# A change to a kernel

A Trainium2 kernel in raw Bass for eight cores. Each change is traced through the code before it is run; then its result is given, and at the end why.

## The inputs

From the reference program:

~~~python
D_MODEL = 1024
BATCH = 1
SEQ = 1024
DEPTH = 1
N_MEM = 256
MEM_HEADS = 4
MEM_HEAD_DIM = D_MODEL // MEM_HEADS
HEAD_DIM = 64
SWA_HEADS = D_MODEL // HEAD_DIM
SWA_KV_HEADS = 4
WINDOW = 128
BLOCK = 128
REL_BUCKETS = 32
REL_MAX_DIST = 128
CONV_WIDTH = D_MODEL
CONV_K = 3
D_FF = 2816
EPS = 1e-6
NEG_INF = -1e30
POS_PAD = 1 << 30
Q_WIDTH = SWA_HEADS * HEAD_DIM
KV_WIDTH = SWA_KV_HEADS * HEAD_DIM
IN_WIDTHS = (Q_WIDTH, KV_WIDTH, KV_WIDTH, CONV_WIDTH, CONV_WIDTH, CONV_WIDTH, D_MODEL, D_MODEL)
IN_WIDTH = Q_WIDTH + 2 * KV_WIDTH + 3 * CONV_WIDTH + 2 * D_MODEL
kernel_name = "hybrid_gated_swa_shortconv_macaron"
_drawn_inputs = setup_inputs
def setup_inputs(seed: int = 0) -> dict:
    key = jax.random.key(seed)
    ks = jax.random.split(key, 24)
    f32 = jnp.float32
    def dense(k, shape, fan_in):
        return jax.random.normal(k, shape, f32) * (fan_in ** -0.5)
    def gain(k, shape):
        return 1.0 + 0.05 * jax.random.normal(k, shape, f32)
    L = DEPTH
    x = jax.random.normal(ks[0], (BATCH, SEQ, D_MODEL), f32)
    mem = jax.random.normal(ks[1], (BATCH, N_MEM, D_MODEL), f32)
    offsets = jax.random.randint(ks[2], (BATCH, 1), 0, 1024, dtype=jnp.int32)
    positions = offsets + jnp.arange(SEQ, dtype=jnp.int32)[None, :]
    return {
        "x": x,
        "mem": mem,
        "positions": positions,
        "rel_bias": 0.5 * jax.random.normal(ks[3], (REL_BUCKETS, SWA_HEADS), f32),
        "ffn1_norm": gain(ks[4], (L, D_MODEL)),
        "ffn1_w_gu": dense(ks[5], (L, D_MODEL, 2 * D_FF), D_MODEL),
        "ffn1_w_down": dense(ks[6], (L, D_FF, D_MODEL), D_FF),
        "mix_norm": gain(ks[7], (L, D_MODEL)),
        "w_in": dense(ks[8], (L, D_MODEL, IN_WIDTH), D_MODEL),
        "sinks": 0.5 * jax.random.normal(ks[9], (L, SWA_HEADS), f32),
        "conv_w": dense(ks[10], (L, CONV_K, CONV_WIDTH), CONV_K),
        "w_out": dense(ks[11], (L, D_MODEL, D_MODEL), D_MODEL),
        "xattn_norm": gain(ks[12], (L, D_MODEL)),
        "mem_norm": gain(ks[13], (L, D_MODEL)),
        "xattn_wq": dense(ks[14], (L, D_MODEL, D_MODEL), D_MODEL),
        "xattn_wkv": dense(ks[15], (L, D_MODEL, 2 * D_MODEL), D_MODEL),
        "xattn_wo": dense(ks[16], (L, D_MODEL, D_MODEL), D_MODEL),
        "ffn2_norm": gain(ks[17], (L, D_MODEL)),
        "ffn2_w_gu": dense(ks[18], (L, D_MODEL, 2 * D_FF), D_MODEL),
        "ffn2_w_down": dense(ks[19], (L, D_FF, D_MODEL), D_FF),
        "final_norm": gain(ks[20], (D_MODEL,)),
    }
def setup_inputs(seed=0):
    import zlib
    import numpy as np
    out = dict(_drawn_inputs(seed))
    spreads = {}
    factors = {'sinks': 8.0, 'xattn_norm': 8.0, 'mem_norm': 8.0, 'ffn2_norm': 3.254}
    for name, (base, spread) in spreads.items():
        noise = np.random.default_rng([zlib.crc32(name.encode()), seed]).standard_normal(out[name].shape)
        drawn = base * np.exp(spread * noise) if base else spread * noise
        out[name] = __import__('jax').numpy.asarray(drawn.astype(out[name].dtype))
    for name, factor in factors.items():
        out[name] = (out[name] * factor).astype(out[name].dtype)
    return out
~~~

## The kernel

This version passes the check below. Parts that the changes do not touch are left out, as marked.

~~~python
from contextlib import ExitStack
import numpy as np
import concourse.bass as bass
from concourse import mybir
F32, F32R, BF16, I32 = mybir.dt.float32, mybir.dt.float32r, mybir.dt.bfloat16, mybir.dt.int32
ALU, ACT, AX = mybir.AluOpType, mybir.ActivationFunctionType, mybir.AxisListType
CORES = 8
P = 128
D, S, F, M = 1024, 1024, 2816, 256
HALF = 512
DT, MT = D // P, M // P
HEADS, KVH, HD = 16, 4, 64
GROUP = HEADS // KVH
PAIRS = HEADS // 2
MEM_HEADS, MHD = 4, 256
BUCKETS, MAX_DIST, WINDOW = 32, 128, 128
EPS, MASKED = 1e-6, 1e30
POS_PAD, POS_HIGH = 1 << 30, 1 << 16
KEYS = 2 * P
TAPS = 3
CONV_TOK = P + TAPS - 1
BLOCK = 1024
FC = 256
CHUNKS = F // FC
BIAS_ROUNDS = 8
# ... lines 26 to 32 stand in the diff
            yield ("gu", n, c), 4
            if c >= 2:
                yield ("down", n, c - 2), 2
        yield ("down", n, CHUNKS - 2), 2
        yield ("down", n, CHUNKS - 1), 2
    yield from ffn(0)
    for j in range(3):
        yield ("mk", j), 1
    yield ("kv",), 4
    for c in range(2):
        yield ("q", c), 4
    for i in range(DT):
        yield ("cu", i), 2
    for name in ("b0", "b1", "ga0", "gc0", "ga1", "gc1"):
        yield (name,), 4
    for j in range(3, 6):
        yield ("mk", j), 1
    for c in range(2):
        yield ("wo", c), 4
    for j in range(6, 8):
        yield ("mk", j), 1
    for c in range(2):
        yield ("xq", c), 4
    for c in range(2):
        yield ("mv", c), 4
    for c in range(2):
        yield ("xo", c), 4
    yield from ffn(1)
FIRST, END = {}, {}
BLOCKS = 0
for _step, _n in stream():
    FIRST[_step] = BLOCKS
# ... lines 65 to 71 stand in the diff
SCORE_SLOT = (1, 2, 4, 5, 7, 8, 10, 11)
TURN_SLOT = tuple(s + 2 for s in SCORE_SLOT)
VALUE_SLOT = tuple(s + 3 for s in SCORE_SLOT)
CONV_TURN_SLOT = 14
GATES = ("b0", "b1", "ga0", "gc0", "ga1", "gc1")
GATE_BANK = {name: 4 + n % 3 for n, name in enumerate(GATES)}
MK_BANK = (6, 7, 6, 7, 6, 7, 6, 7)
GAIN_MEM = 4
AHEAD_PAIRS = [FIRST[("down", 1, c)] // 2 for c in (1, 4, 7)]
AHEAD_AT = [FIRST[("mv", 0)] + n for n in (10, 14, 18)]
RING = [m for m in range(BLOCKS // 2) if m not in AHEAD_PAIRS]
def slot_end(i):
    return END[("cu", i)] if i < DT else FIRST[("b0",)] + 2 * (i - DT + 1)
MEM_AFTER = FIRST[("gu", 0, MEM_AT - 2)]
def hs(h):
# ... lines 87 to 93 stand in the diff
        def sem(name):
            return ctx.enter_context(nc.semaphore(name))
        def overlay(*groups):
            size = lambda g: sum(int(np.prod(s[1:])) * (2 if d == BF16 else 4) for _, s, d in g)
            found, biggest = [], max(groups, key=size)
            for g in groups:
                if g is not biggest:
                    with ExitStack() as inner:
                        found += [inner.enter_context(nc.sbuf_tensor(*t)) for t in g]
            found += [ctx.enter_context(nc.sbuf_tensor(*t)) for t in biggest]
            byname = {t.name: t for t in found}
            return [byname[n] for g in groups for n, _, _ in g]
        raw = sb("raw", [P, RAW, BLOCK])
        wsp = sb("wsp", [P, SPLIT, 2, BLOCK], F32R)
        xs = sb("xs", [P, 2, D])
        hT = sb("hT", [P, 2, DT, 2 * P], F32R)
        memhT, gfin, result = overlay([("memhT", [P, 2, DT, M], F32R)],
                                      [("gfin", [P, D], F32), ("result", [P, D], F32)])
        kmT, ipos, ihigh, ilow, fhigh, flow, dhigh, dlow, wrap, mask = overlay(
            [("kmT", [P, 2, DT, M], F32R)],
# ... lines 114 to 117 left out
        (sil, act, actT, early, memx, memtok, hot, inrange,
         qtok, att, qT, pt, kz, vv, cv, ktok, gc, rbc, cuw, cuv, ahead_pad, ahead) = overlay(
            [("sil", [P, 2, 2, FC], F32), ("act", [P, 2, 2, FC], F32), ("actT", [P, 2, 2, 2 * FC], F32R),
             ("early", [P, DT, 2 * P], F32), ("memx", [P, DT, M], F32), ("memtok", [P, MT, D], F32),
             ("hot", [P, KPR, P], F32R), ("inrange", [P, KPR * P], F32)],
            [("qtok", [P, D], F32), ("att", [P, 2, HALF], F32), ("qT", [P, 2, DT, P], F32R),
             ("pt", [P, 2, 2, 4 * P], F32R),
             ("kz", [P, 2, 2, 2, KEYS], F32R), ("vv", [P, 2, 2, KVH * HD], F32R), ("cv", [P, DT, P], F32),
             ("ktok", [P, 2, KVH * HD], F32), ("gc", [P, HALF], F32),
             ("rbc", [P, 2 * P], F32), ("cuw", [P, 2, 2, CONV_TOK], F32), ("cuv", [P, 2, CONV_TOK], F32)],
            [("ahead_pad", [P, 2 * D + 2 * DT * P + 16 * P], F32), ("ahead", [P, 2 * len(AHEAD_PAIRS), BLOCK], F32)])
        junk = sb("junk", [P, D], BF16)
        held = sb("held", [P, CONST_COLS])
        ident = sb("ident", [P, P])
        ones = sb("ones", [P, P])
# ... lines 133 to 136 left out
        rstd = sb("rstd", [P, 6, 2])
        qscale = sb("qscale", [P, 2])
        nmx = sb("nmx", [P, HEADS])
        rsum = sb("rsum", [P, HEADS])
        rden = sb("rden", [P, HEADS])
        cnmx = sb("cnmx", [P, MEM_HEADS])
        crsum = sb("crsum", [P, MEM_HEADS])
        crden = sb("crden", [P, MEM_HEADS])
        bank = [ctx.enter_context(nc.psum_tensor(f"bank{n}", [P, HALF], F32))[:, :] for n in range(8)]
        rel_dram = nc.dram_tensor("rel_dram", (KEYS, P), F32)
# ... lines 147 to 159 stand in the diff
        made_consts, eps_made, tab_ready = sem("made_consts"), sem("eps_made"), sem("tab_ready")
        tab_high = sem("tab_high")
        rooted, rstd_made = sem("rooted"), sem("rstd_made")
        squared = sem("squared")
        qscale_made = sem("qscale_made")
        diag_made, rbc_mm, rbc_made = sem("diag_made"), sem("rbc_mm"), sem("rbc_made")
        h_high, h_low = sem("h_high"), sem("h_low")
        x_added, x_turned = sem("x_added"), sem("x_turned")
        silu_done, act_made, act_turned = sem("silu_done"), sem("act_made"), sem("act_turned")
        actT_high, actT_low, half_summed = sem("actT_high"), sem("actT_low"), sem("half_summed")
# ... lines 170 to 196 left out
        rep = early[:, :, :].rearrange("p (a b) t -> p a (b t)", a=2)
# ... lines 198 to 205 left out
        def come(n):
            if n // 2 in AHEAD_PAIRS:
                return ahead[:, 2 * AHEAD_PAIRS.index(n // 2) + n % 2, :]
            return raw[:, (2 * RING.index(n // 2) + n % 2) % RAW, :]
# ... lines 210 to 212 left out
            return (0, 1) if f == 0 else (1,)
        def per_tile(f, c, i):
            return 2 * c + i + 1 if f == 0 else 2 * CHUNKS + c + 1
        def chunk(f, c):
            return CHUNKS * f + c + 1
        def gu_bank(f, c, i):
            if f == 0:
                return bank[i] if c == 1 else bank[4 + i]
            return bank[6 + c % 2]
        def acc_bank(f, i, half):
# ... lines 223 to 228 stand in the diff
        def channel(norm, kt):
            return DT * norm + kt + 1
        def values_of(s):
            return (bank[7][:, :].rearrange("p (j g part d) -> p part j g d", j=2, g=2, part=2),
                    att[:, s // 2, :].rearrange("p (g j d) -> p j g d", g=2, j=GROUP)[:, s % 2 * 2:s % 2 * 2 + 2])
        def cu_bank(n):
            return bank[(6, 4, 5)[n % 3]]
        def x_bank(p):
            return bank[(4, 5, 2, 3)[p]]
        def tok_cols(norm):
            return slice(0, 2 * P) if norm < 2 else slice(P, 2 * P)
        block = ctx.enter_context(nc.Block())
        @block.sync
        def _(sp):
            def fetch(k):
                if k >= RAW // 2:
                    sp.wait_ge(*lows(2 * RING[k - RAW // 2] + 1))
                slot = 2 * k % RAW
                sp.dma_start(raw[:, slot:slot + 2, :].rearrange("p a n -> p (a n)"), weights[RING[k], :, :]
                             ).then_inc(raw_in[k % (RAW // 2)], 16)
            def fetch_ahead(k):
                sp.wait_ge(block_done, END[("mk", 5)])
                sp.dma_start(ahead[:, 2 * k:2 * k + 2, :].rearrange("p a n -> p (a n)"), weights[AHEAD_PAIRS[k], :, :]
                             ).then_inc(ahead_in[k], 16)
            def distances(r):
                if r == 0:
                    sp.wait_ge(rel_out, 16)
                    sp.wait_ge(h_low, DT)
                if r >= 2:
                    sp.wait_ge(hot_made, r - 1)
                for g in range(4):
# ... lines 260 to 273 stand in the diff
            for k, m in list(enumerate(RING))[HALVED // 2:]:
                if m == FIRST[("gu", 0, 3)] // 2:
                    sp.wait_ge(rel_made, 1)
                    sp.dma_start(bass.AP(rel_dram, 0, [[P, P], [P * P, 2], [1, P]]),
                                 dhigh[:, 0:2 * P].rearrange("p (a q) -> p a q", a=2)).then_inc(rel_out, 16)
# ... lines 279 to 286 stand in the diff
                    sp.wait_ge(block_done, END[("mv", 1)])
                    sp.dma_start(gfin[:, :], bass.AP(final_gain.tensor, 0, [[0, P], [1, D]])).then_inc(gfin_in, 16)
            sp.wait_ge(scaled_out[0], 1)
            sp.dma_start(out[:, hs(0)], result[:, hs(0)]).then_inc(out_done, 16)
            sp.wait_ge(out_done, 32)
        @block.gpsimd
        def _(pool):
            pool.memset(ident[:, :], 0.0).then_inc(made_consts, 1)
            pool.memset(ones[:, :], 1.0).then_inc(made_consts, 1)
            pool.wait_ge(made_consts, 2)
            pool.affine_select(out=ident[:, :], in_=ident[:, :], compare_op=ALU.not_equal, fill=1.0,
                               base=0, pattern=[[-1, P]], channel_multiplier=1).then_inc(made_consts, 1)
            pool.wait_ge(high_made, 2)
            pool.dma_start(ipos[:, :], places).then_inc(pos_in, 16)
            pool.wait_ge(high_made, MEM_AFTER)
            pool.dma_start(memtok[:, :, :], mem).then_inc(mem_in, 16)
            pool.dma_start(memx[:, :, :], memT).then_inc(mem_in, 16)
            pool.wait_ge(const_in, 16)
# ... lines 305 to 310 left out
            for i in range(DT):
# ... lines 312 to 327 left out
            pool.wait_ge(gfin_in, 16)
            pool.wait_ge(x_added, ADDED[3] + 1)
            pool.tensor_tensor(result[:, hs(0)], xs[:, 1, hs(0)], gfin[:, hs(0)], ALU.mult).then_inc(gained[0], 1)
        @block.tensor
        def _(pe):
# ... lines 333 to 336 left out
            def parts(n, a, b):
                return [wsp[:, n % SPLIT, part, a:b] for part in range(2)]
            def both(src, kt, cols):
                return [src[:, part, kt, cols] for part in range(2)]
            def rows(step, blocks, outs, tokens, source, norm=None):
                for b in blocks:
                    n = FIRST[step] + b
                    if n >= HALVED:
                        pe.wait_ge(*lows(n))
                    for k in range(2):
                        kt = 2 * b + k
                        if n < HALVED:
                            pe.wait_ge(*((half_low, n + 1), lows(n))[k])
                        if norm is not None:
                            pe.wait_ge(h_low, channel(norm, kt))
                        for o, cols in zip(outs, tokens):
                            ins = three(o, both(source, kt, cols), parts(n, k * HALF, (k + 1) * HALF),
                                        kt == 0, kt == DT - 1)
                    ins.then_inc(block_done, 1)
            def columns(n, o, source, cols):
                pe.wait_ge(*lows(n))
                for kt in range(DT):
                    ins = three(o, parts(n, kt * P, (kt + 1) * P), both(source, kt, cols), kt == 0, kt == DT - 1)
                ins.then_inc(block_done, 1)
            def conv_columns(n, o):
                pe.wait_ge(*lows(FIRST[("cu", 0)] + n))
                conv_tokens = slice(2 * P - CONV_TOK, 2 * P)
                for kt in range(DT):
                    w_high, w_low = parts(FIRST[("cu", 0)] + n, kt * P, (kt + 1) * P)
# ... lines 366 to 371 stand in the diff
                    pe.wait_ge(act_made, per_tile(f, c - 1 - (c == 2), 1))
# ... lines 373 to 378 stand in the diff
                        after_first_block()
            def turn_act(f, c):
                tiles = tiles_of(f)
                W = len(tiles) * P
                pe.wait_ge(act_made, per_tile(f, c, len(tiles) - 1))
                if c >= 1:
                    pe.wait_ge(actT_low, chunk(f, c) - 1)
                if f == 0 and c == MEM_AT:
                    pe.wait_ge(rbc_made, 1)
                for k in range(2):
                    for i in range(len(tiles)):
                        ins = pe.transpose(turn_bank(f)[:, k * W + i * P:k * W + (i + 1) * P],
                                           act[:, c % 2, i, k * P:(k + 1) * P], ident[:, :])
                ins.then_inc(act_turned, 1)
            def down(f, c):
                tiles = tiles_of(f)
                W = len(tiles) * P
                pe.wait_ge(actT_low, chunk(f, c))
                def product(k, half):
                    n = FIRST[("down", f, c)] + k
                    pe.wait_ge(*lows(n))
                    for i in range(len(tiles)):
                        ins = three(acc_bank(f, i, half),
                                    [actT[:, c % 2, part, k * W + i * P:k * W + (i + 1) * P] for part in range(2)],
                                    parts(n, half * HALF, (half + 1) * HALF), c == 0 and k == 0,
                                    c == CHUNKS - 1 and k == 1)
                    return ins
# ... lines 406 to 414 left out
            def bias_round(r, s):
# ... lines 416 to 420 left out
                for k in range(KPR // 2):
                    ins = pe.matmul(bank[7][:, k * 8 * HEADS:(k + 1) * 8 * HEADS], hot[:, s * KPR // 2 + k, :],
                                    tabs[:, :, :].rearrange("p a n -> p (a n)"), start=True, stop=True)
                ins.then_inc(bias_mm, 1)
            def spread(use, o):
                pe.wait_ge(diag_made, 2 * use + 2)
                for t in range(2):
                    ins = pe.matmul(o[:, tok(t)], ones[:, :], diag[:, t, :], start=True, stop=True)
                ins.then_inc(rbc_mm, 1)
            def turn_x(stage, p, o):
                tiles = (0, 1) if stage == 1 else (1,)
                W = len(tiles) * P
                for k in range(2):
                    for i, t in enumerate(tiles):
                        kt = 2 * p + k
                        ins = pe.transpose(o[:, k * W + i * P:k * W + (i + 1) * P], xs[:, t, kt * P:(kt + 1) * P],
                                           ident[:, :])
                ins.then_inc(x_turned, 1)
            def memory_keys(j):
                if j >= 2:
                    pe.wait_ge(mk_low, j - 1)
                columns(FIRST[("mk", j)], bank[MK_BANK[j]][:, 0:M], memhT, slice(0, M))
# ... lines 443 to 450 stand in the diff
                    if with_bias:
                        bias_round(c - 3, 0)
                    if c >= 2:
                        down(f, c - 2)
                    if with_bias:
                        bias_round(c - 3, 1)
                    if f == 0 and c == MEM_AT:
                        pe.wait_ge(actT_low, chunk(0, c - 1))
                        spread(0, turn_bank(0))
                turn_act(f, CHUNKS - 1)
                down(f, CHUNKS - 2)
# ... lines 462 to 468 stand in the diff
            for p in range(4):
                pe.wait_ge(x_added, ADDED[1] - 2 + 2 * (p // 2))
                if p >= 2:
                    pe.wait_ge(h_low, channel(1, 2 * (p - 2) + 1))
                turn_x(1, p, bank[4 + p % 2])
                if p == 1:
                    pe.wait_ge(bias_made, 2 * BIAS_ROUNDS)
                    memory_keys(1)
            memory_keys(2)
            rows(("kv",), range(4), [bank[0], bank[1]], [tok(0), tok(1)], hT, norm=1)
# ... lines 479 to 482 left out
            for pr in range(2):
                for t in range(2):
                    ins = pe.transpose(bank[4][:, pr * KEYS + t * P:pr * KEYS + (t + 1) * P],
                                       ktok[:, t, pr * P:(pr + 1) * P], ident[:, :])
            ins.then_inc(k_turned, 1)
            rows(("q", 1), range(4), [bank[3]], [tok(1)], hT)
            def turn_q(c, o):
                pe.wait_ge(q_made, c + 1)
                for k in range(4):
                    ins = pe.transpose(o[:, k * P:(k + 1) * P], qtok[:, (4 * c + k) * P:(4 * c + k + 1) * P], ident[:, :])
                ins.then_inc(q_turned, 1)
            turn_q(0, bank[5])
            def scores(j):
# ... lines 496 to 503 left out
                three(bank[j % 2][:, :], both(qT, j, slice(0, P)),
                      [kz[:, part, j // 4, :, :].rearrange("p g k -> p (g k)") for part in range(2)],
                      True, True).then_inc(qk_done, 1)
            def turn_weights(j):
# ... lines 508 to 510 left out
                for g in range(2):
                    for t in range(2):
                        ins = pe.transpose(bank[2 + j % 2][:, (2 * g + t) * P:(2 * g + t + 1) * P],
                                           bias[:, pair_head(j, g), tok(t)], ident[:, :])
                ins.then_inc(p_turned, 1)
            def values(j):
# ... lines 517 to 519 left out
                elif j % 2 == 0:
                    pe.wait_ge(values_summed, j // 2)
                for g in range(2):
                    kvh = pair_head(j, g) // GROUP
                    at = (2 * (j % 2) + g) * 2 * HD
                    for t in range(2):
                        p_high, p_low = (pt[:, j % 2, part, (2 * g + t) * P:(2 * g + t + 1) * P] for part in range(2))
                        v_cols = slice(kvh * HD, (kvh + 1) * HD)
                        pe.matmul(bank[7][:, at:at + 2 * HD], p_high, vv[:, :, t, v_cols], start=t == 0, stop=False)
                        ins = pe.matmul(bank[7][:, at:at + HD], p_low, vv[:, 0, t, v_cols], start=False, stop=t == 1)
                ins.then_inc(pv_done, 1)
            for i in range(SLOTS):
                if i < DT:
                    for n in (2 * i, 2 * i + 1):
                        if n == 0:
                            pe.wait_ge(mk_low, 3)
                        elif n == 1:
                            pe.wait_ge(kz_low, 2)
                        elif n == 2:
# ... lines 539 to 542 left out
                else:
                    name, blocks = GATES[(i - DT) // 2], range(2 * (i % 2), 2 * (i % 2) + 2)
                    gate = (i - DT) // 2
                    if i % 2 == 0 and gate < 3:
                        pe.wait_ge(cu_summed, 2 * DT - 2 + gate)
                    elif i % 2 == 0:
# ... lines 549 to 553 left out
                if i in SCORE_SLOT:
                    scores(SCORE_SLOT.index(i))
                if i in TURN_SLOT:
                    turn_weights(TURN_SLOT.index(i))
                if i in VALUE_SLOT:
                    values(VALUE_SLOT.index(i))
                if i == CONV_TURN_SLOT:
                    pe.wait_ge(scored, PAIRS)
                    for e in range(2):
                        pe.wait_ge(conv_made, 4 * e + 4)
                        for k in range(4):
                            ins = pe.transpose(bank[e][:, k * P:(k + 1) * P], cv[:, 4 * e + k, :], ident[:, :])
                        ins.then_inc(conv_turned, 1)
            def turn_merged(e):
                pe.wait_ge(merged, e + 1)
                for k in range(4):
                    ins = pe.transpose(bank[2 + e][:, k * P:(k + 1) * P], att[:, e, k * P:(k + 1) * P], ident[:, :])
                ins.then_inc(m_turned, 1)
# ... lines 572 to 579 left out
            for c in range(2):
                n0 = FIRST[("wo", c)]
                pe.wait_ge(bconv, 2)
                for b in range(4):
                    if c == 0 and b % 2 == 0:
                        pe.wait_ge(mT_low, b // 2 + 1)
                    rows(("wo", c), (b,), [bank[c]], [slice(0, P)], qT)
# ... lines 587 to 594 left out
            def turn_xq(c):
                pe.wait_ge(xq_made, c + 1)
                for k in range(4):
                    ins = pe.transpose(bank[2 + c][:, k * P:(k + 1) * P], qtok[:, (4 * c + k) * P:(4 * c + k + 1) * P],
                                       ident[:, :])
                ins.then_inc(xq_turned, 1)
            def cross_scores(pr):
# ... lines 602 to 604 left out
                for h in (2 * pr, 2 * pr + 1):
                    for k in range(2):
                        ins = three(bank[pr][:, h % 2 * M:(h % 2 + 1) * M], both(qT, 2 * h + k, slice(0, P)),
                                    both(kmT, 2 * h + k, slice(0, M)), k == 0, k == 1)
                ins.then_inc(xqk_done, 1)
            def turn_cross(pr):
                for h in (2 * pr, 2 * pr + 1):
                    pe.wait_ge(xnormed, h + 1)
                    for m in range(MT):
                        at = (h % 2 * MT + m) * P
                        ins = pe.transpose(bank[2 + pr][:, at:at + P], sx[:, h, m * P:(m + 1) * P], ident[:, :])
                ins.then_inc(xp_turned, 1)
            def cross_values(pr):
                pe.wait_ge(xpt_low, pr + 1)
                pe.wait_ge(mv_low, 2 * pr + 2)
                for h in (2 * pr, 2 * pr + 1):
                    for d in range(2):
                        at = (h % 2 * 2 + d) * P
                        for m in range(MT):
                            ins = three(bank[6 + pr][:, at:at + P],
                                        [vm[:, part, m, (2 * h + d) * P:(2 * h + d + 1) * P] for part in range(2)],
                                        [px[:, pr, part, (h % 2 * MT + m) * P:(h % 2 * MT + m + 1) * P]
                                         for part in range(2)], m == 0, m == 1)
                ins.then_inc(xpv_done, 1)
            turn_xq(0)
            v_rows = lambda c, blocks: rows(("mv", c), blocks, [bank[6 - 2 * c], bank[7 - 2 * c]],
                                            [slice(0, P), slice(P, 2 * P)], memhT)
# ... lines 632 to 637 left out
            pe.wait_ge(h_low, channel(2, DT - 1))
# ... lines 639 to 650 left out
            for c in range(2):
                for b in range(4):
# ... lines 653 to 657 left out
                    rows(("xo", c), (b,), [bank[c]], [slice(0, P)], hT)
            ffn(1, lambda: turn_half(1))
        @block.scalar
        def _(e):
            emitted = 0
            def keep(upto):
                nonlocal emitted
                for n in range(emitted, min(upto, BLOCKS)):
                    if n // 2 in AHEAD_PAIRS:
                        e.wait_ge(ahead_in[AHEAD_PAIRS.index(n // 2)], 16)
                    else:
                        turn, slot = divmod(RING.index(n // 2), RAW // 2)
                        e.wait_ge(raw_in[slot], 16 * (turn + (2 * slot >= HALVED)))
# ... lines 671 to 677 left out
            def high(norm, kt, source):
                e.activation(hT[:, 0, kt, tok_cols(norm)], source, ACT.Copy, scale=gn[:, norm, kt:kt + 1]
                             ).then_inc(h_high, 1)
# ... lines 681 to 688 left out
                             bias=epst[:, 0:1], scale=1.0 / D).then_inc(rooted, 1)
            def high_turned(stage, p, o):
                W = 2 * P if stage == 1 else P
                e.wait_ge(x_turned, 4 * (stage - 1) + p + 1)
                for k in range(2):
                    high(stage, 2 * p + k, o[:, k * W:(k + 1) * W])
            def mk_evac(j):
                after(END[("mk", j)])
                e.activation(kmT[:, 0, j, :], bank[MK_BANK[j]][:, 0:M], ACT.Copy).then_inc(mk_high, 1)
            e.dma_start(held[:, :], consts).then_inc(const_in, 16)
            e.wait_ge(made_consts, 2)
            e.activation(junk[:, 0:1], ones[:, 0:1], ACT.Copy)
# ... lines 701 to 709 stand in the diff
                    e.wait_ge(first_in[n], 16)
# ... lines 711 to 717 stand in the diff
                def actT_high_of(c):
                    e.wait_ge(act_turned, chunk(f, c))
                    e.activation(actT[:, c % 2, 0, 0:len(tiles) * 2 * P], turn_bank(f)[:, 0:len(tiles) * 2 * P], ACT.Copy
                                 ).then_inc(actT_high, 1)
                for c in range(CHUNKS):
                    after(END[("gu", f, c)])
                    if c == 0:
                        e.wait_ge(rstd_made, 1 if f == 0 else 5)
                    for i, t in enumerate(tiles):
                        e.activation(sil[:, c % 2, i, :], gu_bank(f, c, i)[:, 0:FC], ACT.Silu,
# ... lines 728 to 730 left out
                    if f == 0 and c == MEM_AT:
                        e.wait_ge(mem_in, 32)
                        square_root((0, 1), 4, memtok, 2)
                    if f == 0 and c == MEM_AT + 2:
                        e.wait_ge(mem_scaled, DT)
# ... lines 736 to 748 left out
            square_root((0, 1), 1, xs, 4)
# ... lines 750 to 769 left out
            for g in range(2):
                own = slice(g * HD, (g + 1) * HD)
# ... lines 772 to 775 left out
            def exponents(j):
                e.wait_ge(maxed, j + 1)
                for g in range(2):
                    h = pair_head(j, g)
                    ins = e.activation(bias[:, h, :], bias[:, h, :], ACT.Exp, bias=nmx[:, h:h + 1],
                                       accum_out=rsum[:, h:h + 1])
                ins.then_inc(exp_done, 1)
# ... lines 783 to 803 left out
            for i in range(SLOTS):
                if i < DT:
                    after(slot_end(i) - 1)
                    conv_high(2 * i)
                if i - 1 in VALUE_SLOT[1::2]:
                    value_high(VALUE_SLOT[1::2].index(i - 1))
                keep(slot_end(i) + SPLIT - 2)
                if i - 1 in SCORE_SLOT:
                    exponents(SCORE_SLOT.index(i - 1))
                after(slot_end(i))
                if i < DT:
# ... lines 815 to 817 left out
                if i in TURN_SLOT:
                    pt_high_of(TURN_SLOT.index(i))
                if 1 <= i <= DT:
# ... lines 821 to 823 left out
                if i >= DT and i % 2 == 1:
                    gate_evac(GATES[(i - DT) // 2])
# ... lines 826 to 841 left out
            square_root((1,), 2, xs, 6)
# ... lines 843 to 884 left out
            square_root((1,), 3, xs, 7)
            ffn(1)
            for half in range(2):
                e.wait_ge(x_added, ADDED[3] + half + 1)
                e.wait_ge(squared, 8 + half)
                e.activation(junk[:, hs(half)], xs[:, 1, hs(half)], ACT.Square, accum_out=ss[:, half:half + 1]
# ... lines 891 to 900 left out
        def _(e):
# ... lines 902 to 912 left out
            def low(norm, kt, source):
                e.wait_ge(h_high, channel(norm, kt))
                cols = tok_cols(norm)
                e.scalar_tensor_tensor(out=hT[:, 1, kt, cols], in0=source, scalar=gn[:, norm, kt:kt + 1],
                                       in1=hT[:, 0, kt, cols].bitcast(F32), op0=ALU.mult, op1=ALU.subtract
                                       ).then_inc(h_low, 1)
            def reciprocal(row, tiles, n):
                e.wait_ge(rooted, n)
                part = rstd[:, row, tiles[0]:tiles[-1] + 1]
                e.reciprocal(part, part).then_inc(rstd_made, 1)
                e.wait_ge(rstd_made, n)
            def diagonal(row):
                for t in range(2):
                    e.tensor_scalar(diag[:, t, :], ident[:, :], rstd[:, row, t:t + 1], 1.0, ALU.mult, ALU.mult
                                    ).then_inc(diag_made, 1)
            def low_turned(stage, p, o):
                W = 2 * P if stage == 1 else P
                e.wait_ge(h_high, channel(stage, 2 * p + 1))
                for k in range(2):
                    low(stage, 2 * p + k, o[:, k * W:(k + 1) * W])
            def minus(dst, source, high):
                return e.tensor_tensor(dst, source, high.bitcast(F32), ALU.subtract)
            def add_residual(stage, half, scale):
                tiles = (0, 1) if stage == 0 else (1,)
                for i, t in enumerate(tiles):
                    e.scalar_tensor_tensor(out=xs[:, t, hs(half)], in0=residual_bank(stage, i, half)[:, :], scalar=scale,
                                           in1=xs[:, t, hs(half)], op0=ALU.mult, op1=ALU.add).then_inc(x_added, 1)
            def mk_evac(j):
                keep(END[("mk", j)] + SPLIT - 2)
                e.wait_ge(mk_high, j + 1)
                minus(kmT[:, 1, j, :], bank[MK_BANK[j]][:, 0:M], kmT[:, 0, j, :]).then_inc(mk_low, 1)
# ... lines 944 to 950 stand in the diff
            emitted = HALVED
            keep(SPLIT)
            def look_at_positions():
                steps = 0
                def step(*made):
                    nonlocal steps
                    for ins in made:
                        ins.then_inc(pos_step, 1)
                    steps += len(made)
                    e.wait_ge(pos_step, steps)
                e.wait_ge(pos_in, 16)
                step(e.tensor_scalar(ihigh[:, :], ipos[:, :], 16, None, ALU.arith_shift_right),
                     e.tensor_scalar(ilow[:, :], ipos[:, :], POS_HIGH - 1, None, ALU.bitwise_and))
# ... lines 964 to 982 left out
            def one_hot(r):
                e.wait_ge(rep_in[r % 2], 64 * (r // 2 + 1))
                if r == 0:
                    e.wait_ge(const_in, 16)
# ... lines 987 to 993 left out
            def bias_evac(r, s):
                n, keys = KPR // 2, slice(r * KPR + s * KPR // 2, r * KPR + (s + 1) * KPR // 2)
# ... lines 996 to 999 left out
                parts = bank[7][:, :].rearrange("p (k part g h) -> p part k g h", k=n, part=2, g=4)
# ... lines 1001 to 1006 left out
            def memory_apply():
# ... lines 1008 to 1010 left out
                for kt in range(DT):
                    if kt in (3, 6):
                        keep(END[("down", 0, MEM_AT - 2)] + SPLIT - 2 + kt // 3)
                    e.scalar_tensor_tensor(out=memx[:, kt, :], in0=memx[:, kt, :], scalar=gn[:, GAIN_MEM, kt:kt + 1],
                                           in1=dlow[:, 0:M], op0=ALU.mult, op1=ALU.mult).then_inc(mem_scaled, 1)
            def ffn(f):
                tiles = tiles_of(f)
                def actT_low_of(c):
                    e.wait_ge(actT_high, chunk(f, c))
                    W = len(tiles) * 2 * P
# ... lines 1021 to 1039 left out
                    if f == 0 and c == MEM_AT + 2:
                        e.wait_ge(memh_high, 1)
                        minus(memhT[:, 1, :, :].rearrange("p a m -> p (a m)"),
                              memx[:, :, :].rearrange("p a m -> p (a m)"),
                              memhT[:, 0, :, :].rearrange("p a m -> p (a m)")).then_inc(memh_low, 1)
                    if f == 0 and 2 <= c < 2 + BIAS_ROUNDS:
                        one_hot(c - 2)
                keep(END[("down", f, CHUNKS - 3)] + SPLIT - 2)
                if f == 0:
                    bias_evac(BIAS_ROUNDS - 1, 1)
# ... lines 1050 to 1056 stand in the diff
            e.wait_ge(half_summed, 1)
            add_residual(0, 0, 0.5)
            e.wait_ge(block_done, END[("down", 0, CHUNKS - 1)])
            add_residual(0, 1, 0.5)
            mk_evac(0)
            low_turned(1, 0, bank[4])
            low_turned(1, 1, bank[5])
            mk_evac(1)
            low_turned(1, 2, bank[4])
            low_turned(1, 3, bank[5])
            reciprocal(1, (0, 1), 3)
# ... lines 1068 to 1079 left out
            for g in range(2):
                own = slice(g * HD, (g + 1) * HD)
# ... lines 1082 to 1090 left out
            def score(j):
                h0, h1 = pair_head(j, 0), pair_head(j, 1)
                heads = slice(h0, h1 + 1, h1 - h0)
# ... lines 1094 to 1136 left out
            for i in range(SLOTS):
                if i < DT:
# ... lines 1139 to 1141 left out
                if i < DT:
# ... lines 1143 to 1145 left out
                if i in SCORE_SLOT:
                    score(SCORE_SLOT.index(i))
                if i in TURN_SLOT:
                    j = TURN_SLOT.index(i)
                    e.wait_ge(pt_high, j + 1)
                    minus(pt[:, j % 2, 1, :], bank[2 + j % 2][:, :], pt[:, j % 2, 0, :]).then_inc(pt_low, 1)
                if 1 <= i <= DT:
                    conv_taps(i - 1)
                if i - 1 in VALUE_SLOT[1::2]:
                    value_sum(VALUE_SLOT[1::2].index(i - 1))
# ... lines 1156 to 1228 left out
            e.wait_ge(gfin_in, 16)
            e.wait_ge(x_added, ADDED[3] + 2)
            e.tensor_tensor(result[:, hs(1)], xs[:, 1, hs(1)], gfin[:, hs(1)], ALU.mult).then_inc(gained[1], 1)
# ... lines 1232 to 1238 left out
def weight_blocks(w):
    def moving(m):
        return m.reshape(DT // 2, 2, P, HALF).transpose(0, 2, 1, 3).reshape(-1, P, BLOCK)
    def still(m):
        return m.reshape(DT, P, P).transpose(1, 0, 2).reshape(1, P, BLOCK)
# ... lines 1244 to 1248 left out
    for step, _ in stream():
        name = step[0]
        if name == "gu":
            gu, n = w[f"ffn{step[1] + 1}_w_gu"][0], step[2] * FC
            yield moving(np.concatenate([gu[:, n:n + FC], gu[:, F + n:F + n + FC]], 1))
        elif name == "down":
            yield w[f"ffn{step[1] + 1}_w_down"][0][step[2] * FC:(step[2] + 1) * FC].reshape(2, P, BLOCK)
        elif name == "mk":
            yield still(w["xattn_wkv"][0][:, step[1] * P:(step[1] + 1) * P])
        elif name == "mv":
            yield moving(w["xattn_wkv"][0][:, D:][:, hs(step[1])])
        elif name == "kv":
            yield moving(np.concatenate([k, v], 1))
        elif name == "q":
            yield moving(q[:, hs(step[1])])
        elif name == "cu":
            cols = slice(step[1] * P, (step[1] + 1) * P)
            yield np.concatenate([still(c[:, cols]), still(u[:, cols])], 0)
        elif name in GATES:
            yield moving(gates[name[:-1]][:, hs(int(name[-1]))])
        else:
            yield moving(w[{"wo": "w_out", "xq": "xattn_wq", "xo": "xattn_wo"}[name]][0][:, hs(step[1])])
def launch_arrays(x, mem, positions, rel_bias, ffn1_norm, mix_norm, sinks, conv_w, xattn_norm, mem_norm, ffn2_norm,
                  final_norm, **w):
    def channels(a):
        return a.reshape(a.shape[0], DT, P).transpose(2, 1, 0)
    def tokens(a):
        return a.reshape(-1, P, D).transpose(1, 0, 2)
    blocks = np.concatenate(list(weight_blocks(w)), 0)
    gains = np.stack([g.reshape(DT, P).T for g in (ffn1_norm[0], mix_norm[0], xattn_norm[0], ffn2_norm[0], mem_norm[0])], 1)
# ... lines 1279 to 1282 left out
    same = {
        "mem": tokens(mem[0]), "memT": channels(mem[0]),
        "weights": blocks.reshape(BLOCKS // 2, 2, P, BLOCK).transpose(0, 2, 1, 3).reshape(-1, P, 2 * BLOCK),
        "final_gain": final_norm,
        "consts": np.concatenate([gains.reshape(P, -1), table.reshape(P, -1), np.tile(limits, (4, 1)),
                                  channels(conv_w[0]).reshape(P, -1), np.tile(sinks.reshape(1, -1), (P, 1))], 1),
    }
    xp = np.concatenate([np.zeros((P, D), x.dtype), x[0]], 0)
    pp = np.concatenate([np.full(P, POS_PAD, positions.dtype), positions[0]], 0)
    for c in range(CORES):
        near = xp[c * P:(c + 2) * P]
# ... lines 1294 to 1301 stand in the diff
            for arrays in launch_arrays(**{k: np.asarray(v) for k, v in inputs.items()})]
    nc = bass.Bass("TRN2", target_bir_lowering=False)
    args = [nc.dram_tensor(f"in_{n}", maps[0][f"in_{n}"].shape, mybir.dt.from_np(maps[0][f"in_{n}"].dtype),
                           kind="ExternalInput").ap() for n in INPUTS]
    out = nc.dram_tensor("out", (P, D), F32, kind="ExternalOutput").ap()
    build(nc, *args, out)
    results = run_bass_kernel_spmd(nc, maps, core_ids=list(range(CORES))).results
    return np.concatenate([np.asarray(r["out"]) for r in results], 0)[None]
~~~

## The check

Each version is built for the chip and then run in the instruction-level simulator with its race detector on. The run must end, and the outputs must be finite and agree with the reference within bounds. A version can fail by a data race, a semaphore race, a deadlock, NaN or inf, wrong values, a read of memory that it has not written, or a refusal by the build. The simulator fills memory that was never written with NaN and refuses most reads of bytes that still belong to an earlier tile.

## Change 1, to the kernel above

~~~diff
--- before.py
+++ after.py
@@ -26,7 +26,7 @@
 MEM_AT = 6
 KPR = KEYS // 4 // BIAS_ROUNDS
 RAW, SPLIT = 8, 6
-WARM_UP = 15
+WARM_UP, WARM_UP_MORE = 8, 6
 def stream():
     def ffn(n):
         for c in range(CHUNKS):
@@ -65,7 +65,8 @@
     BLOCKS += _n
     END[_step] = BLOCKS
 HALVED = 4
-XT_PARTS = (0, 1, 2, 4, 6, DT)
+X_PARTS = (0, 1, 2, 4, 6, DT)
+X_BANK = (6, 7, 2, 2, 3, 3, 6, 6)
 CONSTS = (5 * DT, 4 * HEADS, 2, DT * TAPS, HEADS)
 AT_GAINS, AT_TABLE, AT_LIMITS, AT_CONV, AT_SINKS, CONST_COLS = (sum(CONSTS[:n]) for n in range(len(CONSTS) + 1))
 SLOTS = DT + 12
@@ -87,7 +88,7 @@
     return slice(h * HALF, (h + 1) * HALF)
 def tok(t):
     return slice(t * P, (t + 1) * P)
-def build(nc, x, xT, mem, memT, weights, consts, places, final_gain, out):
+def build(nc, x, mem, memT, weights, consts, places, final_gain, out):
     with ExitStack() as ctx:
         def sb(name, shape, dt=F32):
             return ctx.enter_context(nc.sbuf_tensor(name, shape, dt))
@@ -147,13 +148,14 @@
         raw_in = [sem(f"raw_in{n}") for n in range(RAW // 2)]
         half_in = [sem(f"half_in{k}") for k in range(2)]
         first_in = {n: sem(f"first_in{n}") for n in range(1, HALVED)}
-        xT_in = [sem(f"xT_in{n}") for n in range(len(XT_PARTS) - 1)]
+        x_in = [sem(f"x_in{n}") for n in range(len(X_PARTS) - 1)]
+        first_turned = sem("first_turned")
         half_high, half_low = sem("half_high"), sem("half_low")
         ahead_in = [sem(f"ahead_in{n}") for n in range(len(AHEAD_PAIRS))]
         high_made = sem("high_made")
         low_made = sem("low_made")
         block_done = sem("block_done")
-        x_in, mem_in, const_in, pos_in, gfin_in = (sem(n) for n in ("x_in", "mem_in", "const_in", "pos_in", "gfin_in"))
+        mem_in, const_in, pos_in, gfin_in = (sem(n) for n in ("mem_in", "const_in", "pos_in", "gfin_in"))
         rel_out = sem("rel_out")
         rep_in = [sem("rep_in0"), sem("rep_in1")]
         out_done = sem("out_done")
@@ -223,6 +225,8 @@
             return bank[2 * i + half]
         def turn_bank(f):
             return bank[6] if f == 0 else bank[2]
+        def first_turn(kt):
+            return bank[X_BANK[kt]][:, kt % 2 * 2 * P:(kt % 2 + 1) * 2 * P]
         def residual_bank(stage, i, half):
             return (acc_bank(0, i, half), bank[half], bank[half], acc_bank(1, i, half))[stage]
         ADDED = (0, 4, 6, 8)
@@ -260,14 +264,14 @@
                     sp.dma_start(rep[32 * g:32 * g + 32, r % 2, :],
                                  bass.AP(rel_dram, (g * KEYS // 4 + r * KPR) * P, [[0, 32], [1, KPR * P]])
                                  ).then_inc(rep_in[r % 2], 16)
-            def fetch_xT(n):
-                part = slice(XT_PARTS[n], XT_PARTS[n + 1])
-                sp.dma_start(early[:, part, :], xT[:, part, :]).then_inc(xT_in[n], 16)
+            def fetch_x(n):
+                part = slice(X_PARTS[n] * P, X_PARTS[n + 1] * P)
+                sp.dma_start(xs[:, :, part], x[:, :, part]).then_inc(x_in[n], 16)
             for k in range(2):
-                fetch_xT(k)
+                fetch_x(k)
                 sp.dma_start(raw[:, 0, hs(k)], weights[0, :, hs(k)]).then_inc(half_in[k], 16)
             for n in range(1, HALVED):
-                fetch_xT(n + 1)
+                fetch_x(n + 1)
                 sp.dma_start(raw[:, n, :], weights[n // 2, :, n % 2 * BLOCK:(n % 2 + 1) * BLOCK]
                              ).then_inc(first_in[n], 16)
             at = {FIRST[("gu", 0, r + 3)] // 2 + (r == 0): r for r in range(BIAS_ROUNDS)}
@@ -279,8 +283,6 @@
                 if m in at:
                     distances(at[m])
                 fetch(k)
-                if 2 * m == RAW - 2:
-                    sp.dma_start(xs[:, :, :], x).then_inc(x_in, 16)
                 if 2 * m in AHEAD_AT:
                     fetch_ahead(AHEAD_AT.index(2 * m))
                 if 2 * m == FIRST[("gu", 1, 4)]:
@@ -366,6 +368,15 @@
                     pe.matmul(o[:, 0:2 * CONV_TOK], w_high, hT[:, :, kt, conv_tokens], start=kt == 0, stop=False)
                     ins = pe.matmul(o[:, 0:CONV_TOK], w_low, hT[:, 0, kt, conv_tokens], start=False, stop=kt == DT - 1)
                 ins.then_inc(block_done, 1)
+            def turn_first(b):
+                for k in range(2):
+                    kt = 2 * b + k
+                    if kt in X_PARTS:
+                        pe.wait_ge(x_in[X_PARTS.index(kt)], 16)
+                    for t in range(2):
+                        ins = pe.transpose(bank[X_BANK[kt]][:, k * 2 * P + t * P:k * 2 * P + (t + 1) * P],
+                                           xs[:, t, kt * P:(kt + 1) * P], ident[:, :])
+                    ins.then_inc(first_turned, 1)
             def gate_up(f, c, after_first_block):
                 tiles = tiles_of(f)
                 if f == 0 and c >= 2:
@@ -373,6 +384,8 @@
                 if f == 1 and c >= 2:
                     pe.wait_ge(act_made, per_tile(f, c - 2, 0))
                 for b in range(4):
+                    if f == 0 and c == 0 and b < 3:
+                        turn_first(b + 1)
                     rows(("gu", f, c), (b,), [gu_bank(f, c, i) for i in range(len(tiles))],
                          [tok(t) for t in tiles], hT, norm=3 * f if c == 0 else None)
                     if b == 0:
@@ -443,8 +456,6 @@
             def ffn(f, after_first_block=lambda: None):
                 for c in range(CHUNKS):
                     gate_up(f, c, after_first_block if c == 0 else lambda: None)
-                    if c == 0 and f == 0:
-                        pe.wait_ge(made_consts, 3)
                     if c >= 1:
                         turn_act(f, c - 1)
                     with_bias = f == 0 and 3 <= c < 3 + BIAS_ROUNDS
@@ -462,7 +473,11 @@
                 down(f, CHUNKS - 1)
             pe.wait_ge(made_consts, 2)
             for _ in range(WARM_UP):
-                pe.matmul(bank[7][:, 0:P], ones[:, :], ones[:, :], start=True, stop=True)
+                pe.matmul(bank[3][:, 0:P], ones[:, :], ones[:, :], start=True, stop=True)
+            pe.wait_ge(made_consts, 3)
+            turn_first(0)
+            for _ in range(WARM_UP_MORE):
+                pe.matmul(bank[3][:, 0:P], ones[:, :], ones[:, :], start=True, stop=True)
             ffn(0)
             pe.wait_ge(memh_low, 1)
             memory_keys(0)
@@ -701,9 +716,8 @@
             e.wait_ge(const_in, 16)
             for kt in range(2 * HALVED):
                 n, k = divmod(kt, 2)
-                if kt in XT_PARTS:
-                    e.wait_ge(xT_in[XT_PARTS.index(kt)], 16)
-                high(0, kt, early[:, kt, :])
+                e.wait_ge(first_turned, kt + 1 if kt < 2 else 2 * n + 2)
+                high(0, kt, first_turn(kt))
                 if n == 0:
                     e.wait_ge(half_in[k], 16)
                 elif k == 0:
@@ -711,7 +725,8 @@
                 e.activation(wsp[:, n, 0, hs(k)], raw[:, n, hs(k)], ACT.Copy).then_inc((half_high, high_made)[k], 1)
             emitted = HALVED
             keep(RAW)
-            e.wait_ge(x_in, 16)
+            for part_in in x_in:
+                e.wait_ge(part_in, 16)
             square_root((0, 1), 0, xs, 0)
             def ffn(f):
                 tiles = tiles_of(f)
@@ -944,7 +959,7 @@
             e.memset(epst[:, :], EPS).then_inc(eps_made, 1)
             for kt in range(2 * HALVED):
                 n, k = divmod(kt, 2)
-                low(0, kt, early[:, kt, :])
+                low(0, kt, first_turn(kt))
                 e.wait_ge((half_high, high_made)[k], n + 1)
                 e.tensor_tensor(wsp[:, n, 1, hs(k)], raw[:, n, hs(k)], wsp[:, n, 0, hs(k)].bitcast(F32), ALU.subtract
                                 ).then_inc((half_low, low_made)[k], 1)
@@ -1050,7 +1065,8 @@
                 actT_low_of(CHUNKS - 1)
             look_at_positions()
             e.wait_ge(made_consts, 3)
-            e.wait_ge(x_in, 16)
+            for part_in in x_in:
+                e.wait_ge(part_in, 16)
             ffn(0)
             e.tensor_copy(bias[:, :, KEYS:].rearrange("p h a -> p (h a)"), snk).then_inc(sink_set, 1)
             keep(END[("down", 0, CHUNKS - 1)] + SPLIT - 2)
@@ -1294,8 +1310,8 @@
         pos_q, pos_k = pp[(c + 1) * P:(c + 2) * P], pp[c * P:(c + 2) * P]
         places = np.concatenate([np.tile(pos_q, (P, 1)), np.tile(pos_k, (P, 1)), pos_q.reshape(P, 1),
                                  pos_k.reshape(2, P).T], 1)
-        yield {"x": tokens(near), "xT": channels(near), **same, "places": places}
-INPUTS = ("x", "xT", "mem", "memT", "weights", "consts", "places", "final_gain")
+        yield {"x": tokens(near), **same, "places": places}
+INPUTS = ("x", "mem", "memT", "weights", "consts", "places", "final_gain")
 def kernel(**inputs):
     from concourse.bass_utils import run_bass_kernel_spmd
     maps = [{f"in_{n}": np.ascontiguousarray(a) for n, a in arrays.items()}
~~~

### Trace

1. Hunks in order.
- Constants: `WARM_UP` goes from 15 to 8, with `WARM_UP_MORE` = 6. `XT_PARTS` becomes `X_PARTS`, and `X_BANK = (6, 7, 2, 2, 3, 3, 6, 6)` is new.
- `build` loses the argument `xT`.
- Semaphores: five `x_in` replace five `xT_in`, the single `x_in` goes, and `first_turned` is new, so the count is unchanged.
- `first_turn(kt)`: 256 columns of a PSUM bank.
- SP: `fetch_x` loads column parts of `xs`; the late whole-`xs` load is gone.
- PE: `turn_first(b)` is new. `gate_up(0, 0)` calls it for b+1, the `made_consts` 3 wait moves earlier, and warm-up goes to bank 3.
- ACT and DVE: `high(0, kt)` and `low(0, kt)` read PSUM instead of `early`. Both engines later wait on all five `x_in`.
- Host: `xT` is removed from the yield and from `INPUTS`.

2. Loads. `X_PARTS` = (0,1,2,4,6,8) gives columns 0:128, 128:256, 256:512, 512:768 and 768:1024. SP issues `fetch_x(0)`, `fetch_x(1)`, then `fetch_x(n + 1)` for n = 1..3, so all five parts load, each on its own semaphore at 16. `x` is [128, 2, 1024], the shape of `xs`, and the slices match. The parts are disjoint, and nothing reads `xs` before its part's wait: PE waits at kt = 0, 1, 2, 4, 6, while kt = 3, 5, 7 lie inside the part already waited for. ACT's squares and DVE's residuals follow the loops over all `x_in`.

3. Removed data. `early` loses its writer; its printed readers at kt 0..7 are both replaced. `rep` is a view of `early` that later DMAs write, still behind `sp.wait_ge(h_low, DT)`. That view is therefore filled by `distances` before `one_hot`, which waits on `rep_in`. No printed reader needs the old contents.

4. Transpose legality. `xs` and `ident` are SBUF F32 and the output is PSUM F32, 128 columns each. Four transposes of a pair fill 512 columns, exactly one bank. A transpose with fp32 output that clears a bank's bits leaves the data, so the first half of the bank survives the second. `ident` is complete at `made_consts` 3, and the wait stands before `turn_first(0)`. The DVE instruction takes one PSUM tensor, `source`, and one SBUF tensor, the high part, which respects the one-PSUM-input rule.

5. PE order. After 8 warm-ups into bank 3, kt 0 goes to bank 6 columns 0:256 and kt 1 to bank 7 columns 256:512 (`first_turned` 1, 2). Then come 6 warm-ups in bank 3. In `gate_up(0,0)`:
- b=0 turns kt 2, 3 into bank 2 (3, 4), then does rows 0.
- b=1 turns kt 4, 5 into bank 3 (5, 6), then rows 1.
- b=2 turns kt 6, 7 into bank 6 (7, 8), then rows 2.
- b=3 does rows 3.
Rows accumulate in banks 4 and 5, so no open group is cleared. Matmuls complete in order on PE, so warm-ups in bank 3 precede kt 4.

6. Does kt 6 overwrite bank 6 before kt 0 was read? Rows 0 and 1 contain `pe.wait_ge(h_low, channel(norm, kt))` up to 4. `low(0, 0)` itself waits on `h_high` 1. Both reads precede the PE write.

7. Does PE write a bank while ACT reads it? ACT waits `kt + 1 if kt < 2 else 2 * n + 2`: 1, 2, 4, 4, 6, 6, 8, 8. For kt 0 the next transpose is in bank 7, another bank. Each pair from kt 2 is complete before its first read. This pairing is closed by that wait.

8. Later users. `turn_act(0, 0)` writes bank 6 after rows 3 waited for `h_low` 8. `down(0, 0)` uses banks 0..3 after the same wait. Bank 7 is next written by `bias_round`, far later. `gate_up(0, 1)` uses banks 0 and 1, which are untouched so far. All are ordered behind the reads.

9. Deadlock? SP issues these loads with no wait. `turn_first(1)` needs only `x_in[2]`, so ACT gets 4 without `h_low`. `turn_first(2)` needs rows 0, hence `h_low` 2, which needs `first_turned` 2. `turn_first(3)` needs `h_low` 4, hence `first_turned` 4. The chain always moves forward.

10. Which two engines read one bank together? ACT's trip for kt=2 does `high(0, 2)` from bank 2 columns 0:256, waits `first_in[1]`, copies `raw` into `wsp`, then trip kt=3 reads bank 2 columns 256:512. DVE's `low(0, 2)` reads bank 2 columns 0:256 once `h_high` is 3. Is ACT's `high(0, 3)` behind DVE's `low(0, 2)`? Its only waits are `first_turned` 4, already met since `turn_first(1)` precedes rows 0, and `first_in[1]`, which is a DMA. No `h_low` is involved. The two reads are unordered.

11. The same for the other pairs: `high(0, 5)` against `low(0, 4)` in bank 3 and `high(0, 7)` against `low(0, 6)` in bank 6. The `first_turned` 6 and 8 values imply only `h_low` 2 and 4. Neither orders the low read of that pair. Before the change the same reads came from SBUF, where no bank rule applies. The Trainium skill's PSUM page states that two different engines on one bank × quadrant collide even when both read disjoint columns. Here both reads cover all 128 partitions.

12. Can they meet in time? ACT's gap between the reads is a 512-column copy, about 613 ns by the errata table of the Trainium skill's page on VectorE. DVE first finishes the 512-column fp32 subtraction of the previous trip, which starts only when ACT's previous copy ends, about 357 ns before `high(0, 2)` ends. That subtraction takes about 594 to 690 ns, and `low(0, 2)` then takes about 392 ns. DVE's read thus ends about 630 to 725 ns after `high(0, 2)`, past ACT's restart at about 613 ns. The overlap is plausible, not only theoretical.

13. A contrast in the code: `low_turned` first waits for `h_high` of channel 2p+1, so DVE starts only after both ACT reads of that bank. The new path calls `low(0, kt)` directly and has no such wait.

14. Remaining places. The warm-up count alters only time. `first_turned` has a single incrementing engine with ordered completions. The host tuple and the argument order of `build` agree.

15. Weighing. Values, memory lifetime, build rules and progress all close. The one open place is the unordered pair of ACT and DVE reads of banks 2, 3 and 6, first at kt 2/3. Whether the detector reports a conflict of two reads is uncertain; if it does not, the version should pass, with the rewrite of bank 6 closed by the `h_low` wait. The forecast is a PSUM bank conflict at `high(0, 3)` against `low(0, 2)`.

Verdict before the run: it fails with a data race (chance of passing: 42 in 100).

### Result

The version failed with a data race.

~~~text
PsumBankConflict: PSUM bank conflict (core 0): DVE READ(bank2) and the earlier Activation READ(bank2) both use PSUM bank 2, partitions 0-31, and nothing orders them: the earlier instruction is Activation instruction #9 and engine DVE is only synchronized with Activation instructions through #7.
Prior Instruction I-3504 : ACT Activation out=[dt.float32r@hT_set+768:[[4096, 128], [1, 256]]] in=[dt.float32@bank2_set+256:[[512, 128], [1, 256]], 0, dt.float32@held_set+3:[[146, 128], [1, 1]], 0] func=ActivationFunctionType.Copy  update:S[h_high]++1
Current Instruction I-4588 : DVE TensorScalarPtr out=[dt.float32r@hT_set+2560:[[4096, 128], [1, 256]]] in=[dt.float32@bank2_set:[[512, 128], [1, 256]], dt.float32@held_set+2:[[146, 128], [1, 1]], dt.float32@hT_set+512:[[4096, 128], [1, 256]]] op0=AluOpType.mult reverse0=False op1=AluOpType.subtract reverse1=False apply_transpose=False is_tensor_scalar_addr=False is_scalar_tensor_tensor=True is_tensor_tensor_scan=False negate_second_output=False  update:S[h_low]++1
~~~

## Trying a fix

Step 10 found it. The prior Activation instruction #9 reads bank2+256 with gain 3, `high(0, 3)`; the current DVE instruction reads bank2 with gain 2, `low(0, 2)`, synchronized only through #7. Giving each pair two banks in `X_BANK` also cures step 11's pairs.

~~~diff
--- before.py
+++ after.py
@@ -67,5 +67,5 @@
 HALVED = 4
 X_PARTS = (0, 1, 2, 4, 6, DT)
-X_BANK = (6, 7, 2, 2, 3, 3, 6, 6)
+X_BANK = (6, 7, 2, 3, 6, 7, 2, 3)
 CONSTS = (5 * DT, 4 * HEADS, 2, DT * TAPS, HEADS)
 AT_GAINS, AT_TABLE, AT_LIMITS, AT_CONV, AT_SINKS, CONST_COLS = (sum(CONSTS[:n]) for n in range(len(CONSTS) + 1))
~~~

`high(0, kt + 1)` and `low(0, kt)` now always read different banks. The new risk is reuse: banks 6 and 7 are rewritten after rows 0 waited for `h_low` 2, banks 2 and 3 after rows 1 waited for `h_low` 4. Later users follow `h_low` 8. Columns, counts and waits stay as they are, so a pass is likely; a second fault hidden in the left-out lines is the remaining doubt. Chance of passing: 89 in 100.

The patched version passed the check.

The run confirms that separate banks remove the reported conflict and that every reuse of banks 2, 3, 6 and 7 is ordered; the patched version was not run on a chip. The patch cures the fault: the two reads may still overlap, but in different banks. It adds no wait and gives up no overlap or part of the change.

## Why change 1 failed

Two engines may not use one PSUM bank × quadrant at once, reads and disjoint columns included; the Trainium skill's PSUM page gives this rule. Before the change both engines read `early` in SBUF, where it does not apply.

By that page a chip would be harmed whenever the reads overlap: status 1004 and mostly wrong data. By the estimates of step 12 such an overlap is possible here.

The trace in hindsight. Steps 10 and 11 decided it and hold.

Step 4 is false: "Four transposes of a pair fill 512 columns, exactly one bank". That holds for pairs 1 to 3 of the failing version; pair 0 puts 256 columns in bank 6 and 256 in bank 7, as step 5 says. The verdict is unaffected, and the patched version spreads every pair over two banks in the same way.

The times in step 12 recount correctly (613, 357, 392 and about 630 to 725 ns), but they are model estimates and settle no overlap. The first result settles step 15's doubt: the detector does report two reads. That run stopped at bank 2, so the same defect at banks 3 and 6 rests on the code. Step 13 shows a second possible cure, a wait in DVE for both ACT reads of the bank; the patched version needs none, because the neighbouring tile that ACT reads next lies in another bank. The waits for `h_low` 2 and 4 in rows 0 and 1 order the rewrites of the banks.

To carry over. When a source that two engines read moves from SBUF to PSUM and two tiles share a bank and a quadrant, check each engine's access to one tile, read or write, against the other engine's access to its neighbour. A wait for one tile's count covers that tile and the earlier ones, not the next tile in the same bank.
